# A change to a kernel

A Trainium2 kernel in Tile. Each change is traced through the code before it is run; then its result is given, and at the end why.

## The inputs

From the reference program:

~~~python
D_MODEL = 1024
BATCH = 1
SEQ = 512
DEPTH = 1
CHUNK = 64
MIX_WIDTH = D_MODEL
CONV_W = MIX_WIDTH // 2
LRU_W = MIX_WIDTH - CONV_W
N_CONV_HEADS = 8
N_LRU_HEADS = 8
CONV_HD = CONV_W // N_CONV_HEADS
LRU_HD = LRU_W // N_LRU_HEADS
SHORT_CONV_K = 3
LRU_CONV_K = 4
LRU_C = 8.0
N_IN = 3 * CONV_W + 2 * LRU_W
PEER_HEADS = 8
PEER_TOPK = 16
N_KEYS = 128
N_EXPERTS = N_KEYS * N_KEYS
PEER_DK = 128
PEER_DK_HALF = PEER_DK // 2
PEER_BLOCK = 128
EPS = 1e-6
MIX_WIDTH_2 = D_MODEL
MOBA_WIDTH = MIX_WIDTH_2 // 2
MOBA_HEAD_DIM = 64
MOBA_HEADS = MOBA_WIDTH // MOBA_HEAD_DIM
MOBA_BLOCK = 256
MOBA_TOPK = 3
QUERY_CHUNK = 128
GDN_WIDTH = MIX_WIDTH_2 - MOBA_WIDTH
GDN_HEAD_DIM = 128
GDN_HEADS = GDN_WIDTH // GDN_HEAD_DIM
GDN_CONV = 4
GDN_CHUNK = 64
IN_SPLITS = (MOBA_WIDTH,) * 4 + (GDN_WIDTH,) * 4 + (GDN_HEADS, GDN_HEADS)
IN_WIDTH = sum(IN_SPLITS)
RMS_EPS = 1e-6
NEG_INF = -1e30
_drawn_inputs = setup_inputs
def setup_inputs(seed=0):
    out = dict(first_inputs(seed))
    for name, value in second_inputs(seed + 1).items():
        if name != "x":
            out[name + "_2"] = value
    return out
def setup_inputs(seed=0):
    import zlib
    import numpy as np
    out = dict(_drawn_inputs(seed))
    spreads = {}
    factors = {'norm1_g': 3.989, 'b_r': 8.0, 'b_i': 8.0, 'gn_a': 7.615, 'gn_b': 7.588, 'norm2_g': 5.241}
    for name, (base, spread) in spreads.items():
        noise = np.random.default_rng([zlib.crc32(name.encode()), seed]).standard_normal(out[name].shape)
        drawn = base * np.exp(spread * noise) if base else spread * noise
        out[name] = __import__('jax').numpy.asarray(drawn.astype(out[name].dtype))
    for name, factor in factors.items():
        out[name] = (out[name] * factor).astype(out[name].dtype)
    return out
~~~

## The kernel

This version passes the check below. Parts that the changes do not touch are left out, as marked.

~~~python
import math
from contextlib import ExitStack
import numpy as np
import concourse.bass as bass
import concourse.tile as tile
from concourse import mybir
F32 = mybir.dt.float32
F32R = mybir.dt.float32r
F16 = mybir.dt.float16
I32 = mybir.dt.int32
U32 = mybir.dt.uint32
AF = mybir.ActivationFunctionType
OP = mybir.AluOpType
AX = mybir.AxisListType
PSUM = bass.MemoryType.PSUM
DRAM = bass.MemoryType.DRAM
P = 128
T = 512
D = 1024
KC = 8
NK = 128
HP = 8
TK = 16
TD = 384
GT = 32
# ... lines 26 to 28 left out
OG = 8
WRAW = 2
GRATE = 2.36
GRATE2 = 1.5
EPS = 1e-6
BIG = 1e30
GSCALE = 2.0 ** 14
# ... lines 36 to 42 stand in the diff
    _COLS[_name] = (_n, _n + _w)
    _n += _w
NCOLS = _n
# ... lines 46 to 50 left out
NCA = _n
# ... lines 52 to 56 left out
NCB = _n
def _shape_constants():
    p = np.arange(P)
    ca = np.zeros((P, NCA), np.float32)
    ca[:, slice(*_CA["ident"])] = np.eye(P)
    ca[:, slice(*_CA["ones"])] = 1.0
    same = (p[:, None] // 64) == (p[None, :] // 64)
    ca[:, slice(*_CA["blk64"])] = same
    ca[:, slice(*_CA["iota"])] = p[None, :]
    cs = np.zeros((P, 32 + 4 * P), np.float32)
# ... lines 67 to 71 left out
    cb = np.zeros((P, NCB), np.float32)
# ... lines 73 to 88 left out
def _split(k, src, H, L, ecopy="act", esub="pool"):
    nc = k.nc
    if ecopy == "act":
        nc.scalar.activation(out=H, in_=src, func=AF.Copy)
    else:
        nc.vector.tensor_copy(out=H, in_=src)
    eng = nc.vector if esub == "dve" else nc.gpsimd
    eng.tensor_tensor(out=L, in0=src, in1=H.bitcast(F32), op=OP.subtract)
def _mm3(k, ps, lH, lL, rH, rL, start, stop):
    nc = k.nc
# ... lines 99 to 109 stand in the diff
            self.split()
        return self.parts.pop(0)
# ... lines 112 to 118 stand in the diff
        H = k.wp.tile([P, KC, P], F32R, name="wH", tag="wH", bufs=2)
        L = k.wp.tile([P, KC, P], F32R, name="wL", tag="wL", bufs=2)
        _split(k, self.raw.pop(0), H, L)
        if self.srcs:
            self.load()
        self.parts.append((H, L))
def _token_sums(k, pps, groups, tag, bufs):
    nc = k.nc
    ps = pps.tile([P, T], F32, name="ps_ts", tag=tag, bufs=bufs)
    for i, sq in enumerate(groups):
        for tb in range(4):
            for m, q in enumerate(sq):
                nc.tensor.matmul(out=ps[:, i * 4 + tb:i * 4 + tb + 1], lhsT=q[:, tb * P:(tb + 1) * P],
                                 rhs=k.ones[:, 0:1], start=m == 0, stop=m == len(sq) - 1)
    return ps[:, 0:4 * len(groups)]
def _rstd(k, out, src, scale):
    k.nc.scalar.activation(out=out, in_=src, func=AF.Sqrt, scale=scale, bias=k.eps)
    k.nc.vector.reciprocal(out=out, in_=out)
def _row_of(k, pool, pps, vals, tag, bufs):
    nc = k.nc
    dg = pool.tile([P, 4, P], F32, name="dg", tag="dg", bufs=2)
    nc.vector.tensor_tensor(out=dg, in0=k.ident.rearrange("p (o n) -> p o n", o=1).broadcast_to([P, 4, P]),
                            in1=vals.rearrange("p (b o) -> p b o", o=1).broadcast_to([P, 4, P]), op=OP.mult)
    ps = pps.tile([P, T], F32, name="ps_row", tag=tag, bufs=bufs)
    nc.tensor.matmul(out=ps, lhsT=k.ones, rhs=dg.rearrange("p a b -> p (a b)"), start=True, stop=True)
    return ps
# ... lines 145 to 167 left out
def _phase1(k):
    nc, tc, I = k.nc, k.tc, k.I
    with tc.tile_pool(name="p1", bufs=1, reuse_waits="tile") as p1, \
         tc.tile_pool(name="ps1", bufs=1, space=PSUM, reuse_waits="tile") as pps:
        def tile_(name, tag, bufs, shape=(P, T), dt=F32):
            return p1.tile(list(shape), dt, name=name, tag=tag, bufs=bufs)
        def bank(tag, bufs, shape=(P, T)):
            return pps.tile(list(shape), F32, name="ps_" + tag, tag=tag, bufs=bufs)
        c1 = p1.tile([1, D], F32, name="c1")
        nc.sync.dma_start(out=c1, in_=I["c"].rearrange("(o d) -> o d", o=1))
        xT = p1.tile([P, KC, T], F32, name="xT")
# ... lines 179 to 181 left out
        cb = p1.tile([P, D], F32, name="cb")
# ... lines 183 to 186 left out
        def ada(s, dc):
            w = tile_("wada", "wada", 3, (P, D))
            nc.sync.dma_start(out=w, in_=I["wada"][s * 8 + dc])
            o = k.ada[:, s * 8 + dc:s * 8 + dc + 1]
            nc.vector.scalar_tensor_tensor(out=w, in0=w, scalar=1.0, in1=cb, op0=OP.mult, op1=OP.mult, accum_out=o)
            return o
        def ada_group(s):
            for dc in range(KC):
                ada(s, dc)
# ... lines 196 to 240 stand in the diff
        nc.vector.tensor_scalar(out=nkc, in0=kc_, scalar1=-1.0, scalar2=None, op0=OP.mult)
        cs = p1.tile([P, 32 + 4 * P], F32, name="cs")
        nc.sync.dma_start(out=cs, in_=I["cs"])
        sel = cs[:, 0:32].rearrange("p (j h) -> p j h", h=8)
        selT = cs[0:8, 32:].rearrange("p (j c) -> p j c", c=P)
        wri = p1.tile([P, 2, 4, P], F32, name="wri")
        nc.sync.dma_start(out=wri, in_=I["wri"])
        def zchunk(m):
            H, L = k.weights.get()
            ps = bank("zp", 4)
            for kc in range(KC):
                _mm3(k, ps, H[:, kc, :], L[:, kc, :], hH[:, kc, :], hL[:, kc, :], kc == 0, kc == KC - 1)
            return ps
        def pad(n):
            t = tile_("pad", "pad", 2, (P, 3 + T))
            nc.vector.memset(t[:, 0:n], 0.0)
            return t
        def conv(o, src, n, w, j, bias):
# ... lines 259 to 262 left out
            else:
                nc.vector.tensor_scalar(out=o, in0=src[:, n:n + T], scalar1=wc(n), scalar2=None, op0=OP.mult)
            for i in range(n - 1, -1, -1):
# ... lines 266 to 276 stand in the diff
            xc.append(conv(tile_("xc", "xc", 4), xp, 3, "conv_b", j, k.col("conv_b_b", j, 1)))
        for j in range(4):
            for g, lst, b in ((0, rr, "b_r"), (1, ii, "b_i")):
# ... lines 280 to 286 left out
            tt.append(tile_("th", "th", 4))
# ... lines 288 to 292 left out
            nc.vector.scalar_tensor_tensor(out=tt[j], in0=a2, scalar=1.0, in1=tt[j], op0=OP.add, op1=OP.mult)
        for j in range(4):
            nc.scalar.activation(out=tt[j], in_=tt[j], func=AF.Sqrt)
# ... lines 296 to 306 stand in the diff
            cp = pad(2)
            nc.vector.tensor_tensor(out=cp[:, 2:2 + T], in0=gc[j], in1=ps, op=OP.mult)
            cv.append(conv(gc[j], cp, 2, "conv_a", j, None))
        sh2 = ada_group(3)
        yH = tile_("yH", "yH", 1, (P, KC, T), F32R)
        yL = tile_("yL", "yL", 1, (P, KC, T), F32R)
        def headnorm(ys, gname, m0):
            ps = bank("np", 2)
            for j, y in enumerate(ys()):
                sq = tile_("sq", "sq", 2)
# ... lines 317 to 340 left out
        headnorm(branch_b, "gn_b", 4)
        headnorm(branch_a, "gn_a", 0)
# ... lines 343 to 349 stand in the diff
            ps = bank("zp", 4)
            for n, kc in enumerate((4, 5, 6, 7, 0, 1, 2, 3)):
                _mm3(k, ps, H[:, kc, :], L[:, kc, :], yH[:, kc, :], yL[:, kc, :], n == 0, n == KC - 1)
# ... lines 353 to 362 stand in the diff
            t, sh = xa[dc], sh2[:, dc:dc + 1]
            H = k.h2H[:, dc, :]
# ... lines 365 to 404 left out
    def small(name, dt=F32):
        return pool.tile([P, HP, TK], dt, name=name, tag=name, bufs=1)
# ... lines 407 to 419 left out
    for a, b, off, name in ((fl[0], fl[1], -12.0, "sel1"), (fl[2], fl[3], 0.0, "sel2")):
# ... lines 421 to 437 left out
def _peer(k, psum):
    nc, tc, I = k.nc, k.tc, k.I
    sb = ExitStack()
    pa = sb.enter_context(tc.tile_pool(name="pa", bufs=1, reuse_waits="tile"))
    rctx = ExitStack()
    pr = rctx.enter_context(tc.tile_pool(name="pr", bufs=1, side="right", reuse_waits="tile"))
    psS = psum.enter_context(tc.tile_pool(name="psS", bufs=2, space=PSUM, reuse_waits="tile"))
# ... lines 445 to 452 left out
        H, L = k.weights.get()
        ps = psS.tile([P, TD], F32, name="psS", tag="S")
        for kc in range(KC):
# ... lines 456 to 468 left out
    with ExitStack() as bctx:
        pb = bctx.enter_context(tc.tile_pool(name="pb", bufs=1, reuse_waits="tile"))
        psX = bctx.enter_context(tc.tile_pool(name="psX", bufs=6, space=PSUM, reuse_waits="tile"))
# ... lines 472 to 481 left out
                s = pq.tile([P, 2 * NK], F32, name="sc", tag="sc", bufs=3)
# ... lines 483 to 488 left out
        pq = qctx.enter_context(tc.tile_pool(name="pq", bufs=1, reuse_waits="tile"))
# ... lines 490 to 492 left out
        for kc in range(KC):
# ... lines 494 to 503 left out
            sk = pq.tile([P, 2 * NK], F32, name="sk", tag="sk", bufs=2)
# ... lines 505 to 512 left out
        po = bctx.enter_context(tc.tile_pool(name="po", bufs=1, reuse_waits="tile"))
# ... lines 514 to 525 left out
        def spread(b, iT, gHL):
            for gq in range(P // GT):
                st = po.tile([P, NK, GT], F32, name="st", tag="st", bufs=2)
                for to in range(GT // OG):
# ... lines 530 to 537 left out
                    for n, eng in ((0, nc.vector), (1, nc.gpsimd if to % 2 else nc.vector)):
                        o = po.tile([P, NK, OG], F16, name="ohB", tag="ohB%d" % n, bufs=2)
                        last = eng.tensor_tensor(out=o, in0=E, in1=bc(gHL[:, n, :]), op=OP.mult)
# ... lines 541 to 553 left out
        r1 = route(1)
        r2 = route(2)
        spread(1, *r1)
        r3 = route(3)
# ... lines 558 to 561 left out
    pc = sb.enter_context(tc.tile_pool(name="pc", bufs=1, reuse_waits="tile"))
    psV = psum.enter_context(tc.tile_pool(name="psV", bufs=1, space=PSUM, reuse_waits="tile"))
    pv = [[psV.tile([P, 512], F32, name="pv%d%d" % (b, h)) for h in range(2)] for b in range(3)]
# ... lines 565 to 572 left out
        for hf in range(2):
# ... lines 574 to 586 left out
        row = k.px.tile([P, D], F32, name="row", tag="row", bufs=4)
# ... lines 588 to 600 left out
            k.acc0 = k.px.tile([P, D], F32, name="acc0")
# ... lines 602 to 607 left out
    for c in range(NK):
# ... lines 609 to 617 left out
        r3 = r.rearrange("p (g t) -> p g t", t=GT)
# ... lines 619 to 642 left out
        elif c == 4:
# ... lines 644 to 646 left out
            k.px = k.ctx.enter_context(tc.tile_pool(name="px", bufs=1, side="right", reuse_waits="tile"))
# ... lines 648 to 652 left out
    k.xT = []
    for i in range(4):
        o = k.px.tile([P, 2, T], F32, name="x2T", tag="row", bufs=4)
        nc.sync.dma_start(out=o, in_=k.x1d[2 * i:2 * i + 2].rearrange("a p t -> p a t"))
        k.xT += [o[:, 0, :], o[:, 1, :]]
    sb.close()
# ... lines 659 to 671 stand in the diff
    wt = p4.tile([P, KC, 8], F32, name="wt")
    nc.sync.dma_start(out=wt, in_=I["wtail"])
# ... lines 674 to 692 stand in the diff
        return pps.tile(list(shape), F32, name="ps_" + name, tag=tag, bufs={"pp": 2, "ps": 3, "pa": 2, "po": 1}[tag])
    def rstd(out, src, scale):
        _rstd(k, out, src, scale)
    def row_of(vals):
        return _row_of(k, p4, pps, vals, "ps", 3)
    def row_sb(vals, name):
        ps = row_of(vals)
        o = p4.tile([P, T], F32, name=name)
        nc.scalar.activation(out=o, in_=ps, func=AF.Copy)
        return o
    fp = small("fp", 8)
    nc.vector.tensor_tensor(out=fp, in0=fg, in1=pre, op=OP.mult)
    two = p4.tile([P, KC, 2], F32, name="two")
# ... lines 706 to 712 stand in the diff
        ps = bank("pt", "pa", (P, 4, P))
        for b in range(4):
# ... lines 715 to 721 left out
        sq = tile_("sq", "tmp", 3)
        nc.scalar.activation(out=sq, in_=x, func=AF.Square)
        for (H, L), ps in zip(first, kq):
# ... lines 725 to 728 left out
    sums = bank("sumT", "ps", (P, 4, 2))
    for tb in range(4):
        nc.tensor.matmul(out=sums[:, tb, :], lhsT=s2[0:2, tb * P:(tb + 1) * P], rhs=k.ident[0:2, 0:2],
                         start=True, stop=True)
    r1, r2, m3 = small("r1", 4), small("r2", 4), small("m3", 4)
    rstd(r1, sums[:, :, 0], 1.0 / D)
    nc.vector.tensor_tensor(out=m3, in0=r1, in1=r1, op=OP.mult)
    nc.vector.tensor_tensor(out=m3, in0=m3, in1=sums[:, :, 1], op=OP.mult)
# ... lines 737 to 749 stand in the diff
        return ps
    ps = bank("gates", "pa")
    for kc in range(KC):
# ... lines 753 to 756 left out
    ps = bank("gatesT", "ps", (P, 4, 8))
    for tb in range(4):
# ... lines 759 to 771 left out
    ps = bank("gc", "ps", (P, 32))
# ... lines 773 to 778 left out
    def qkv(m, n, tag, bufs):
        ps = kq.pop(0) if kq else proj(m)
        xp = tile_("xp", "xp", 2, (P, 3 + T))
        nc.vector.memset(xp[:, 0:3], 0.0)
        nc.vector.tensor_tensor(out=xp[:, 3:], in0=ps, in1=row2, op=OP.mult)
        o = tile_(tag, tag, bufs)
        wc = lambda i: k.col("conv2", i * 12 + n, 1)
        nc.scalar.activation(out=o, in_=xp[:, 3:3 + T], func=AF.Copy, scale=wc(3))
        for i in (2, 1, 0):
# ... lines 788 to 793 stand in the diff
    idb = k.ident.rearrange("p (o n) -> p o n", o=1).broadcast_to([P, 4, P])
    flat = lambda t: t.rearrange("p a b -> p (a b)")
    hcols = lambda t, h: t[:, h * 4:h * 4 + 4]
# ... lines 797 to 807 stand in the diff
    def gram(a, b):
        ps = pps.tile([P, 4, P], F32, name="ps_gr", tag="ps", bufs=3)
        for tb in range(4):
# ... lines 811 to 820 stand in the diff
            o = tile_("sq", "tmp", 3)
            nc.scalar.activation(out=o, in_=t, func=AF.Square)
            sq.append([o])
        rkq = p4.tile([P, 8], F32, name="rkq", tag="rkq", bufs=2)
        rstd(rkq, _token_sums(k, pps, sq, "ps", 3), 1.0)
        rk, rq = rkq[:, 0:4], rkq[:, 4:8]
        nc.vector.tensor_scalar(out=rq, in0=rq, scalar1=128.0 ** -0.5, scalar2=None, op0=OP.mult)
        sc = p4.tile([P, 3, 4], F32, name="ksc", tag="ksc", bufs=2)
        brk, bek, kdk = sc[:, 0, :], sc[:, 1, :], sc[:, 2, :]
# ... lines 830 to 836 stand in the diff
        row = row_of(hcols(gcum, h))
        e = tile_("eR", "eR", 2)
# ... lines 839 to 841 left out
        for tb in range(4):
# ... lines 843 to 854 left out
        X = tile_("X", "X", 2, (P, 4, P))
        XT = tile_("XT", "XT", 2, (P, 4, P))
        for n in range(6):
            AM = tile_("AM", "AM", 2, (P, 4, P))
# ... lines 859 to 865 stand in the diff
            ps = mm4(AM, X)
            P1 = tile_("P1", "P1", 2, (P, 4, P))
# ... lines 868 to 873 left out
            else:
                ps2 = mm4(P1, XT)
            nc.vector.tensor_tensor(out=XT, in0=XT, in1=ps2, op=OP.subtract)
# ... lines 877 to 884 stand in the diff
        inT.append(it_)
        nc.vector.tensor_tensor(out=q, in0=q, in1=e, op=OP.mult)
        yield
        ps = tokmajor(kT)
# ... lines 889 to 895 left out
        ps = tokmajor(vT)
        nc.vector.tensor_tensor(out=vb, in0=ps, in1=bc(hcols(beta, h)), op=OP.mult)
        nc.scalar.activation(out=u_all[:, :, h, :], in_=mm4(XT, vb), func=AF.Copy)
# ... lines 899 to 955 stand in the diff
            off = hh * 64
            rows = slice(off, off + 64)
            slope = 2.0 ** -(h + 1)
            pr = []
            for qb in range(4):
# ... lines 961 to 964 left out
                lg = tile_("lg", "lg", 5)
                nc.vector.scalar_tensor_tensor(out=lg[:, 0:nk], in0=C["alibi"][:, 384 - qb * P:512], scalar=slope,
                                               in1=ps[:, 0:nk], op0=OP.mult, op1=OP.add)
                mx = p4.tile([P, 2], F32, name="mx", tag="mx", bufs=6)
                nc.vector.tensor_reduce(out=mx[:, 0:1], in_=lg[:, 0:nk], axis=AX.X, op=OP.max)
                nc.vector.tensor_scalar(out=mx[:, 0:1], in0=mx[:, 0:1], scalar1=-1.0, scalar2=None, op0=OP.mult)
                nc.scalar.activation(out=lg[:, 0:nk], in_=lg[:, 0:nk], func=AF.Exp, bias=mx[:, 0:1],
                                     accum_out=mx[:, 1:2])
# ... lines 973 to 978 stand in the diff
                for qb in range(kb, 4):
                    nc.tensor.transpose(ps[:, (qb - kb) * P:(qb - kb + 1) * P], pr[qb][:, kb * P:(kb + 1) * P], k.ident)
                pT = tile_("pT", "pT", 3)
                if kb % 2:
                    nc.vector.tensor_copy(out=pT[:, 0:nq], in_=ps[:, 0:nq])
                else:
# ... lines 985 to 1038 stand in the diff
    k.nc, k.tc, k.I, k.O, k.upto = nc, tc, I, O, upto
    with ExitStack() as ctx:
        k.ctx = ctx
        cp = ctx.enter_context(tc.tile_pool(name="const", bufs=1))
        k.wp = ctx.enter_context(tc.tile_pool(name="wp", bufs=1))
# ... lines 1044 to 1050 stand in the diff
        cols = cp.tile([P, NCOLS], F32, name="cols")
        nc.sync.dma_start(out=cols, in_=I["cols"])
        k.vrows = I["vR"].rearrange("a b d -> (a b) d")
        k.ada = cp.tile([P, 48], F32, name="ada")
        k.ident = ca[:, slice(*_CA["ident"])]
        k.ones = ca[:, slice(*_CA["ones"])]
# ... lines 1057 to 1060 left out
        def col(name, i=0, n=None):
            a, b = _COLS[name]
            return cols[:, a + i:(b if n is None else a + i + n)]
        k.col = col
        k.neglam = cp.tile([P, 4], F32, name="neglam")
        nc.vector.tensor_scalar(out=k.neglam, in0=col("lam"), scalar1=-1.0, scalar2=None, op0=OP.mult)
        def new_hid():
# ... lines 1068 to 1082 stand in the diff
            nc.sync.dma_start(out=O["h2H"], in_=k.h2H.bitcast(F32))
            nc.sync.dma_start(out=O["h2L"], in_=k.h2L.bitcast(F32))
            nc.sync.dma_start(out=O["x1"], in_=k.x1d)
# ... lines 1086 to 1088 left out
        pv = _peer(k, psum)
        _mixer2(k, psum, pv)
def layout(inp):
    a = {n: np.asarray(v) for n, v in inp.items()}
    f = np.ascontiguousarray
    z = {}
    tiles = lambda w: f(w.reshape(KC, P, -1, P).transpose(2, 1, 0, 3))
    colv = lambda v: v.reshape(-1, P).T
# ... lines 1097 to 1108 stand in the diff
            o = (h % 2) * 64
            wri[o:o + 64, g, h // 2, o:o + 64] = a[n][0, h]
    z["wri"] = wri
    sk = np.zeros((P, HP, 2 * NK), np.float32)
# ... lines 1113 to 1118 left out
    z["uT"] = f(eu.reshape(NK, NK, KC, P).transpose(1, 3, 2, 0))
    z["vR"] = f(ev.reshape(NK, NK, D).transpose(1, 0, 2))
    cols = np.zeros((P, NCOLS), np.float32)
# ... lines 1122 to 1131 stand in the diff
    put("conv_b", colv(a["conv_b_w"][0].reshape(-1)))
    put("conv2", colv(a["conv_w_2"][0].reshape(-1)))
    put("gdn_norm", colv(a["gdn_norm_w_2"][0]))
    put("a_log", np.repeat(a["a_log_2"][0], 4)[None, :])
    put("dt_bias", np.repeat(a["dt_bias_2"][0], 4)[None, :])
# ... lines 1137 to 1153 stand in the diff
~~~

## The check

Each version is built for the chip and then run in the instruction-level simulator with its race detector on. The run must end, and the outputs must be finite and agree with the reference within bounds. A version can fail by a data race, a semaphore race, a deadlock, NaN or inf, wrong values, a read of memory that it has not written, or a refusal by the build. The simulator fills memory that was never written with NaN and refuses most reads of bytes that still belong to an earlier tile. Tile gives a tile its slot at its first write; tiles of one tag take their slots in the order in which the code first writes them, while other ready work may be reordered; a deadlock over slots is found when the kernel is built.

## Change 1, to the kernel above

~~~diff
--- before.py
+++ after.py
@@ -36,7 +36,7 @@
 _COLS = {}
 _n = 0
 for _name, _w in (
-    ("b_ada", 48), ("norm1_g", 8), ("norm2_g", 8), ("final_g", 8), ("pre", 8), ("post", 8),
+    ("b_ada", 48), ("norm1_g", 8), ("norm2_g", 8), ("final_g", 8), ("pre", 8),
     ("conv_a", 12), ("conv_b", 16), ("conv_b_b", 4), ("b_r", 4), ("b_i", 4), ("lam", 4),
     ("gn_a", 4), ("gn_b", 4), ("conv2", 48), ("gdn_norm", 1), ("a_log", 16), ("dt_bias", 16),
 ):
@@ -99,11 +99,20 @@
     nc.tensor.matmul(out=ps, lhsT=lH, rhs=rH, start=start, stop=False)
     nc.tensor.matmul(out=ps, lhsT=lH, rhs=rL, start=False, stop=False)
     nc.tensor.matmul(out=ps, lhsT=lL, rhs=rH, start=False, stop=stop)
+VTB = 2
+NACT = 8
+PLAN = [(16, 8), (16, 40), (24, 60)]
+REC = []
+RECMODE = False
+ORDER = [20, 16, 24, 21, 17, 25, 22, 18, 26, 23, 19, 27] + [a * 4 + j for j in range(4) for a in range(4)] + [28, 29, 30, 31]
 class _Weights:
     def __init__(self, k, srcs):
-        self.k, self.srcs, self.raw, self.parts = k, srcs, [], []
-    def get(self):
+        self.k, self.srcs, self.raw, self.parts, self.n = k, srcs, [], [], 0
+    def get(self, m=None):
         k = self.k
+        if m is not None:
+            REC.append(m)
+            if not RECMODE: assert ORDER[len(REC) - 1] == m
         while self.srcs and len(self.raw) < 2:
             self.load()
         while self.raw and len(self.parts) < 2:
@@ -112,7 +121,9 @@
     def load(self):
         k = self.k
         t = k.wp.tile([P, KC, P], F32, name="wraw", tag="wraw", bufs=WRAW)
-        k.nc.sync.dma_start(out=t, in_=self.srcs.pop(0))
+        eng = k.nc.scalar if self.n < NACT else k.nc.sync
+        self.n += 1
+        eng.dma_start(out=t, in_=self.srcs.pop(0))
         self.raw.append(t)
     def split(self):
         k = self.k
@@ -196,45 +207,39 @@
             o = k.ada[:, s * 8:s * 8 + 8]
             nc.vector.tensor_tensor(out=o, in0=o, in1=k.col("b_ada", s * 8, 8), op=OP.add)
             return o
-        def rms_row(ps):
-            o = tile_("rrow", "rrow", 1)
-            _rstd(k, o, ps, 1.0 / D)
-            return o
-        def add_square(ps, dc):
-            sq = tile_("sq", "sq", 2)
+        sqs = []
+        def add_square(dc):
+            sq = tile_("sq8", ("th", "gc")[dc // 4], 4)
             nc.scalar.activation(out=sq, in_=xT[:, dc, :], func=AF.Square)
-            nc.tensor.matmul(out=ps, lhsT=k.ones, rhs=sq, start=dc == 0, stop=dc == KC - 1)
-        sq = []
+            sqs.append(sq)
+            if dc:
+                nc.vector.tensor_tensor(out=sqs[0], in0=sqs[0], in1=sq, op=OP.add)
+        def rms_row():
+            r = tile_("rms", "rms", 2, (P, 4))
+            _rstd(k, r, _token_sums(k, pps, [[sqs[0]]], "np", 2), 1.0 / D)
+            sqs.clear()
+            return _row_of(k, p1, pps, r, "np", 2)
         for dc in range(KC):
-            sq.append(tile_("sq8", ("th", "gc")[dc // 4], 4))
-            nc.scalar.activation(out=sq[dc], in_=xT[:, dc, :], func=AF.Square)
-            if dc:
-                nc.vector.tensor_tensor(out=sq[0], in0=sq[0], in1=sq[dc], op=OP.add)
-        ps = bank("np", 2)
-        nc.tensor.matmul(out=ps, lhsT=k.ones, rhs=sq[0], start=True, stop=True)
-        row = rms_row(ps)
+            add_square(dc)
+        row = rms_row()
         hH, hL = k.new_hid()
         A1 = p1.tile([P, 8], F32, name="A1")
-        W4H = tile_("W4H", "yH", 1, (P, 4, KC, P), F32R)
-        W4L = tile_("W4L", "yL", 1, (P, 4, KC, P), F32R)
-        xn = []
-        for dc in range(KC):
-            o = tile_("xn", ("gate0", "gate1")[dc // 4], 4)
-            nc.vector.tensor_tensor(out=o, in0=xT[:, dc, :], in1=row, op=OP.mult)
-            xn.append(o)
+        first = [bank(*b) for b in (("zp", 4),) * 4 + (("np", 2),) * 2 + (("gp", 2),) * 2]
         for dc in range(KC):
             sc, sh = ada(1, dc), ada(0, dc)
-            if dc % 2 == 0:
-                raw = k.wp.tile([P, KC, P], F32, name="wraw", tag="wraw", bufs=WRAW)
-                nc.sync.dma_start(out=raw, in_=I["w_in"][12 + dc // 2])
-                _split(k, raw, W4H[:, dc // 2], W4L[:, dc // 2])
             nc.vector.tensor_tensor(out=sc, in0=sc, in1=k.col("b_ada", 8 + dc, 1), op=OP.add)
             nc.vector.tensor_tensor(out=sh, in0=sh, in1=k.col("b_ada", dc, 1), op=OP.add)
             A = A1[:, dc:dc + 1]
             nc.vector.scalar_tensor_tensor(out=A, in0=sc, scalar=1.0, in1=k.col("norm1_g", dc, 1),
                                            op0=OP.add, op1=OP.mult)
-            nc.vector.tensor_scalar(out=xn[dc], in0=xn[dc], scalar1=A, scalar2=sh, op0=OP.mult, op1=OP.add)
-            _split(k, xn[dc], hH[:, dc, :], hL[:, dc, :])
+            t = tile_("xn", ("gate0", "gate1")[dc // 4], 4)
+            with tc.issue_after(mod.ins) if dc else ExitStack():
+                nc.vector.tensor_tensor(out=t, in0=xT[:, dc, :], in1=row, op=OP.mult)
+            mod = nc.vector.tensor_scalar(out=t, in0=t, scalar1=A, scalar2=sh, op0=OP.mult, op1=OP.add)
+            _split(k, t, hH[:, dc, :], hL[:, dc, :])
+            H, L = k.weights.get()
+            for j in range(8):
+                _mm3(k, first[j], H[:, j, :], L[:, j, :], hH[:, dc, :], hL[:, dc, :], dc == 0, dc == KC - 1)
         kc_ = _softplus(k, p1, k.neglam, 4, "lru_k")
         nc.vector.tensor_scalar(out=kc_, in0=kc_, scalar1=8.0, scalar2=None, op0=OP.mult)
         nkc = p1.tile([P, 4], F32, name="nkc")
@@ -266,11 +271,11 @@
                 nc.vector.scalar_tensor_tensor(out=o, in0=src[:, i:i + T], scalar=wc(i), in1=o,
                                                op0=OP.mult, op1=OP.add)
             return o
-        xr = [bank("zp", 4) for j in range(4)]
-        for kc in range(KC):
-            for j in range(4):
-                _mm3(k, xr[j], W4H[:, j, kc, :], W4L[:, j, kc, :], hH[:, kc, :], hL[:, kc, :], kc == 0, kc == KC - 1)
-        xc, rr, ii, tt, aa = [], [], [], [], []
+        xr = first[0:4]
+        xc, rr, ii, tt, aa, gc = [], [], [], [], [], []
+        for j in range(4):
+            gc.append(tile_("gcv", "gc", 4))
+            nc.scalar.activation(out=gc[j], in_=first[4 + j], func=AF.Copy)
         for j in range(4):
             xp = pad(3)
             nc.scalar.activation(out=xp[:, 3:], in_=xr[j], func=AF.Copy)
@@ -296,11 +301,7 @@
             nc.vector.tensor_tensor(out=ii[j], in0=ii[j], in1=tt[j], op=OP.mult)
             nc.vector.tensor_tensor_scan(out=xc[j], data0=aa[j], data1=ii[j], initial=0.0, op0=OP.mult, op1=OP.add)
         hs = xc
-        gc, cv = [], []
-        for j in range(4):
-            ps = zchunk(4 + j)
-            gc.append(tile_("gcv", "gc", 4))
-            nc.scalar.activation(out=gc[j], in_=ps, func=AF.Copy)
+        cv = []
         g1 = ada_group(2)
         for j in range(4):
             ps = zchunk(8 + j)
@@ -343,7 +344,6 @@
         sc2 = ada_group(4)
         A2 = p1.tile([P, 8], F32, name="A2")
         nc.vector.scalar_tensor_tensor(out=A2, in0=sc2, scalar=1.0, in1=k.col("norm2_g"), op0=OP.add, op1=OP.mult)
-        sums = bank("np", 2)
         xa = []
         for m in range(KC):
             H, L = k.weights.get()
@@ -353,10 +353,10 @@
             nc.vector.scalar_tensor_tensor(out=xT[:, m, :], in0=ps, scalar=g1[:, m:m + 1], in1=xT[:, m, :],
                                            op0=OP.mult, op1=OP.add)
             nc.sync.dma_start(out=k.x1d[m], in_=xT[:, m, :])
-            add_square(sums, m)
+            add_square(m)
             xa.append(tile_("xa", ("gate0", "gate1")[m // 4], 4))
             nc.scalar.activation(out=xa[m], in_=xT[:, m, :], func=AF.Copy, scale=A2[:, m:m + 1])
-        row = rms_row(sums)
+        row = rms_row()
         k.h2H, k.h2L = k.new_hid()
         parts = []
         for dc in range(KC):
@@ -659,13 +659,26 @@
     return pv
 def _mixer2(k, psum, pv):
     nc, tc, I = k.nc, k.tc, k.I
-    ctx = ExitStack()
-    p4 = ctx.enter_context(tc.tile_pool(name="p4", bufs=1, reuse_waits="tile"))
+    ctx, c4 = ExitStack(), ExitStack()
+    p4 = c4.enter_context(tc.tile_pool(name="p4", bufs=1, reuse_waits="tile"))
     def tile_(name, tag, bufs, shape=(P, T), dt=F32):
         return p4.tile(list(shape), dt, name=name, tag=tag, bufs=bufs)
     def small(name, n=16):
         return p4.tile([P, n], F32, name=name)
     xT = k.xT
+    g2 = k.ada[:, 40:48]
+    fg, pre = k.col("final_g"), k.col("pre")
+    tok = [[]]
+    tok[0] = [k.acc0[:, 0:512], k.acc0[:, 512:1024]]
+    for b in range(3):
+        tok.append([])
+        for h in range(2):
+            o = tile_("ptok", *(("kT", 4), ("kT", 4), ("vT", 2))[b])
+            if h == 0:
+                nc.scalar.activation(out=o, in_=pv[b][h], func=AF.Copy)
+            else:
+                nc.vector.tensor_copy(out=o, in_=pv[b][h])
+            tok[-1].append(o)
     cb = p4.tile([P, NCB], F32, name="cb4")
     nc.sync.dma_start(out=cb, in_=I["cb"])
     C = {n: cb[:, slice(*v)] for n, v in _CB.items()}
@@ -674,19 +687,6 @@
     wtH = p4.tile([P, KC, 8], F32R, name="wtH")
     wtL = p4.tile([P, KC, 8], F32R, name="wtL")
     _split(k, wt, wtH, wtL)
-    g2 = k.ada[:, 40:48]
-    fg, pre, post = k.col("final_g"), k.col("pre"), k.col("post")
-    tok = [[]]
-    tok[0] = [k.acc0[:, 0:512], k.acc0[:, 512:1024]]
-    for b in range(3):
-        tok.append([])
-        for h in range(2):
-            o = tile_("ptok", ("X", "XT", "AM")[b], 2)
-            if h == 0:
-                nc.scalar.activation(out=o, in_=pv[b][h], func=AF.Copy)
-            else:
-                nc.vector.tensor_copy(out=o, in_=pv[b][h])
-            tok[-1].append(o)
     psum.close()
     pps = ctx.enter_context(tc.tile_pool(name="ps4", bufs=1, space=PSUM, reuse_waits="tile"))
     def bank(name, tag, shape=(P, T)):
@@ -706,7 +706,7 @@
     nc.vector.memset(two, 1.0)
     nc.vector.tensor_tensor(out=two[:, :, 1], in0=fg, in1=fg, op=OP.mult)
     hH, hL = k.new_hid()
-    first = [k.weights.get() for m in range(2)]
+    first = [k.weights.get(m) for m in (20, 16)]
     kq = [bank("p", "pp") for m in range(2)]
     sums = bank("sums", "po")
     for dc in range(KC):
@@ -737,13 +737,8 @@
     rstd(r2, m3, 1.0 / D)
     nc.vector.tensor_tensor(out=r2, in0=r2, in1=r1, op=OP.mult)
     row2 = row_sb(r2, "row2")
-    row1 = row_sb(r1, "row1")
-    def spill_x3():
-        for dc in range(KC):
-            nc.gpsimd.tensor_tensor(out=xT[dc], in0=xT[dc], in1=row1, op=OP.mult)
-            nc.sync.dma_start(out=k.x3d[dc], in_=xT[dc])
     def proj(m, tag="pp"):
-        H, L = k.weights.get()
+        H, L = k.weights.get(m)
         ps = bank("p", tag)
         for kc in range(KC):
             _mm3(k, ps, H[:, kc, :], L[:, kc, :], hH[:, kc, :], hL[:, kc, :], kc == 0, kc == KC - 1)
@@ -788,6 +783,14 @@
             nc.vector.scalar_tensor_tensor(out=o, in0=xp[:, i:i + T], scalar=wc(i), in1=o, op0=OP.mult, op1=OP.add)
         nc.scalar.activation(out=o, in_=o, func=AF.Silu)
         return o
+    for tb in range(4):
+        for hf in range(2):
+            ps = bank("x2", "pa", (P, 4, P))
+            for j in range(4):
+                nc.tensor.transpose(ps[:, j, :], xT[hf * 4 + j][:, tb * P:(tb + 1) * P], k.ident)
+            o = tile_("x3", "lg", 5)
+            nc.scalar.activation(out=o, in_=ps.rearrange("p a b -> p (a b)"), func=AF.Copy, scale=r1[:, tb:tb + 1])
+            nc.sync.dma_start(out=k.x3d[tb, :, hf * T:(hf + 1) * T], in_=o)
     u_all = p4.tile([P, 4, 4, P], F32, name="u_all")
     glc = p4.tile([P, 4, 8], F32, name="glc")
     nwT, kdec, inT, qT = [], [], [], []
@@ -797,11 +800,11 @@
     def mm4(lhsT, rhs):
         ps = pps.tile([P, 4, P], F32, name="ps_inv", tag="ps", bufs=3)
         for tb in range(4):
-            nc.tensor.matmul(out=ps[:, tb, :], lhsT=lhsT[:, tb, :], rhs=rhs if rhs is k.ident else rhs[:, tb, :],
+            nc.tensor.matmul(out=ps[:, tb, :], lhsT=lhsT[:, tb, :], rhs=rhs[:, tb, :],
                              start=True, stop=True)
         return ps
-    def tokmajor(src):
-        ps = pps.tile([P, 4, P], F32, name="ps_tm", tag="ps", bufs=3)
+    def tokmajor(src, tag="ps"):
+        ps = bank("tm", tag, (P, 4, P))
         for tb in range(4):
             nc.tensor.transpose(ps[:, tb, :], src[:, tb * P:(tb + 1) * P], k.ident)
         return ps
@@ -811,10 +814,13 @@
             bs = slice(tb * P, (tb + 1) * P)
             nc.tensor.matmul(out=ps[:, tb, :], lhsT=a[:, bs], rhs=b[:, bs], start=True, stop=True)
         return ps
-    def delta_inputs(h):
+    def delta_inputs(h, ins):
         kT = qkv(20 + h, 4 + h, "kT", 4)
+        yield
         q = qkv(16 + h, h, "qT", 4)
-        vT = qkv(24 + h, 8 + h, "vT", 2)
+        yield
+        vT = qkv(24 + h, 8 + h, "vT", VTB)
+        yield
         qT.append(q)
         sq = []
         for t in (kT, q):
@@ -830,7 +836,8 @@
         nc.vector.tensor_tensor(out=brk, in0=hcols(beta, h), in1=rk, op=OP.mult)
         nc.vector.tensor_tensor(out=bek, in0=brk, in1=hcols(egc, h), op=OP.mult)
         nc.vector.tensor_tensor(out=kdk, in0=hcols(kds, h), in1=rk, op=OP.mult)
-        return kT, q, vT, rk, rq, brk, bek, kdk
+        ins.append((h, kT, q, vT, rk, rq, brk, bek, kdk))
+        yield
     def delta_head(h, kT, q, vT, rk, rq, brk, bek, kdk):
         def bc(t):
             return t.rearrange("p (b o) -> p b o", o=1).broadcast_to([P, 4, P])
@@ -859,7 +866,7 @@
             mb = C["MbT"][:, n * P:(n + 1) * P].rearrange("p (o n) -> p o n", o=1).broadcast_to([P, 4, P])
             nc.gpsimd.tensor_tensor(out=AM, in0=AT, in1=mb, op=OP.mult)
             if n == 0:
-                nc.vector.tensor_tensor(out=X, in0=idb, in1=mm4(AM, k.ident), op=OP.subtract)
+                nc.vector.tensor_tensor(out=X, in0=idb, in1=tokmajor(flat(AM)), op=OP.subtract)
                 nc.vector.tensor_tensor(out=XT, in0=idb, in1=AM, op=OP.subtract)
                 yield
                 continue
@@ -877,8 +884,6 @@
             yield
         nc.vector.tensor_tensor(out=q, in0=q, in1=row_of(rq), op=OP.mult)
         yield
-        if h == 0:
-            spill_x3()
         ik = k.px.tile([P, 2, 4, P], F32, name="ik", tag="row", bufs=4)
         it_ = ik[:, 0]
         nc.vector.tensor_tensor(out=it_, in0=gram(kT, q), in1=dec, op=OP.mult)
@@ -899,57 +904,61 @@
         w = tile_("nwT", "nwT", 4, (P, 4, P))
         nc.scalar.activation(out=w, in_=mm4(kbe, XT), func=AF.Copy, scale=-1.0)
         nwT.append(flat(w))
-    def in_step(*gens):
-        gens = list(gens)
-        while gens:
-            gens = [g for g in gens if next(g, gens) is not gens]
-    for pair in ((0, 1), (2, 3)):
-        ins = [delta_inputs(h) for h in pair]
-        in_step(*[delta_head(h, *i) for h, i in zip(pair, ins)])
-    S = tile_("S", "AM", 2, (P, 4, P))
-    nc.vector.memset(S, 0.0)
-    for n in range(8):
-        tb, off = n // 2, (n % 2) * 64
-        rows, cs = slice(off, off + 64), slice(n * 64, n * 64 + 64)
-        ps = pps.tile([P, 4, P], F32, name="ps_w", tag="ps", bufs=3)
-        for h in range(4):
-            nc.tensor.matmul(out=ps[rows, h, :], lhsT=nwT[h][:, cs], rhs=S[:, h, :], start=True, stop=True)
-        vn = tile_("vn", "P1", 2, (P, 4, P))
-        nc.vector.tensor_tensor(out=vn[rows], in0=u_all[rows, tb, :, :], in1=ps[rows], op=OP.add)
-        ps = pps.tile([P, 4, P], F32, name="ps_s", tag="ps", bufs=3)
-        for h in range(4):
-            nc.tensor.matmul(out=ps[:, h, :], lhsT=kdec[h][rows, tb, :], rhs=vn[rows, h, :], start=True, stop=True)
-        if n < 7:
-            S2 = tile_("S", "AM", 2, (P, 4, P))
+    azs, yv = [], []
+    def recurrence():
+        S = tile_("S", "AM", 2, (P, 4, P))
+        nc.vector.memset(S, 0.0)
+        for n in range(8):
+            tb, off = n // 2, (n % 2) * 64
+            rows, cs = slice(off, off + 64), slice(n * 64, n * 64 + 64)
+            ps = pps.tile([P, 4, P], F32, name="ps_w", tag="ps", bufs=3)
             for h in range(4):
-                nc.vector.scalar_tensor_tensor(out=S2[:, h, :], in0=S[:, h, :], scalar=glc[:, h, n:n + 1],
-                                               in1=ps[:, h, :], op0=OP.mult, op1=OP.add)
-        po = pps.tile([P, 4, 64], F32, name="ps_oT", tag="ps", bufs=3)
-        for h in range(4):
-            nc.tensor.matmul(out=po[:, h, :], lhsT=S[:, h, :], rhs=qT[h][:, cs], start=True, stop=False)
-            nc.tensor.matmul(out=po[:, h, :], lhsT=vn[rows, h, :], rhs=inT[h][rows, tb, off:off + 64],
-                             start=False, stop=True)
-        for h in range(4):
-            nc.scalar.activation(out=qT[h][:, cs], in_=po[:, h, :], func=AF.Copy)
-        S = S2
-    oT = qT
-    yv = []
+                nc.tensor.matmul(out=ps[rows, h, :], lhsT=nwT[h][:, cs], rhs=S[:, h, :], start=True, stop=True)
+            yield
+            vn = tile_("vn", "P1", 2, (P, 4, P))
+            nc.vector.tensor_tensor(out=vn[rows], in0=u_all[rows, tb, :, :], in1=ps[rows], op=OP.add)
+            ps = pps.tile([P, 4, P], F32, name="ps_s", tag="ps", bufs=3)
+            for h in range(4):
+                nc.tensor.matmul(out=ps[:, h, :], lhsT=kdec[h][rows, tb, :], rhs=vn[rows, h, :], start=True, stop=True)
+            if n < 7:
+                S2 = tile_("S", "AM", 2, (P, 4, P))
+                for h in range(4):
+                    nc.vector.scalar_tensor_tensor(out=S2[:, h, :], in0=S[:, h, :], scalar=glc[:, h, n:n + 1],
+                                                   in1=ps[:, h, :], op0=OP.mult, op1=OP.add)
+            yield
+            po = bank("o", "ps", (P, 4, P))
+            for h in range(4):
+                nc.tensor.matmul(out=po[rows, h, :], lhsT=qT[h][:, cs], rhs=S[:, h, :], start=True, stop=False)
+                nc.tensor.matmul(out=po[rows, h, :], lhsT=inT[h][rows, tb, off:off + 64], rhs=vn[rows, h, :],
+                                 start=False, stop=True)
+            o = u_all[:, tb, :, :]
+            nc.scalar.activation(out=o[rows], in_=po[rows], func=AF.Copy)
+            if off:
+                sq = tile_("sq", "tmp", 3, (P, 4, P))
+                nc.scalar.activation(out=sq, in_=o, func=AF.Square)
+                ss = p4.tile([P, 4], F32, name="ss", tag="ss", bufs=2)
+                nc.vector.tensor_reduce(out=ss, in_=sq, axis=AX.X, op=OP.add)
+                rstd(ss, ss, 1.0 / P)
+                nc.vector.tensor_tensor(out=o, in0=o, op=OP.mult,
+                                        in1=ss.rearrange("p (h o) -> p h o", o=1).broadcast_to([P, 4, P]))
+            S = S2
+            yield
     def attention(j):
         aq, ak = tile_("aq", "aq", 2), tile_("ak", "ak", 2)
         nc.vector.scalar_tensor_tensor(out=aq, in0=proj(j), scalar=0.125, in1=row2, op0=OP.mult, op1=OP.mult)
+        yield
         nc.vector.tensor_tensor(out=ak, in0=proj(4 + j), in1=row2, op=OP.mult)
-        H, L = k.weights.get()
-        ps = pps.tile([P, 4, P], F32, name="ps_v", tag="pp", bufs=2)
-        for tb in range(4):
-            bs = slice(tb * P, (tb + 1) * P)
-            for kc in range(KC):
-                _mm3(k, ps[:, tb, :], hH[:, kc, bs], hL[:, kc, bs], H[:, kc, :], L[:, kc, :], kc == 0, kc == KC - 1)
+        yield
+        vT = tile_("vT", "tmp", 3)
+        nc.vector.tensor_tensor(out=vT, in0=proj(8 + j), in1=row2, op=OP.mult)
+        yield
         av = tile_("av", "av", 2, (P, 4, P))
-        for tb in range(4):
-            nc.scalar.activation(out=av[:, tb, :], in_=ps[:, tb, :], func=AF.Copy, scale=r2[:, tb:tb + 1])
+        nc.scalar.activation(out=av, in_=tokmajor(vT, "pa"), func=AF.Copy)
+        yield
         az = tile_("az", "az", 4)
         nc.vector.tensor_tensor(out=az, in0=proj(12 + j), in1=row2, op=OP.mult)
         nc.scalar.activation(out=az, in_=az, func=AF.Silu)
+        yield
         po = pps.tile([P, T], F32, name="ps_ao", tag="po", bufs=1)
         for hh in range(2):
             h = 2 * j + hh
@@ -973,6 +982,7 @@
                 nc.vector.reciprocal(out=mx[:, 1:2], in_=mx[:, 1:2])
                 nc.vector.tensor_scalar(out=lg[:, 0:nk], in0=lg[:, 0:nk], scalar1=mx[:, 1:2], scalar2=None, op0=OP.mult)
                 pr.append(lg)
+                yield
             for kb in range(4):
                 nq = (4 - kb) * P
                 ps = pps.tile([P, T], F32, name="ps_pT", tag="pa", bufs=2)
@@ -985,54 +995,105 @@
                     nc.scalar.activation(out=pT[:, 0:nq], in_=ps[:, 0:nq], func=AF.Copy)
                 nc.tensor.matmul(out=po[rows, kb * P:T], lhsT=av[:, kb, off:off + 64], rhs=pT[:, 0:nq],
                                  start=kb == 0, stop=kb == 3)
+                yield
         nc.vector.tensor_tensor(out=az, in0=az, in1=po, op=OP.mult)
-        yv.append(az)
-    for j in range(4):
-        attention(j)
-    sq = []
-    for h in range(4):
-        o = tile_("sq", "kT", 4)
-        nc.scalar.activation(out=o, in_=oT[h], func=AF.Square)
-        sq.append([o])
-    ro = small("ro")
-    rstd(ro, _token_sums(k, pps, sq, "ps", 3), 1.0 / P)
-    for h in range(4):
-        z = tile_("dz", "nwT", 4)
-        nc.vector.tensor_tensor(out=z, in0=proj(28 + h), in1=row2, op=OP.mult)
-        nc.scalar.activation(out=z, in_=z, func=AF.Silu)
-        nc.vector.scalar_tensor_tensor(out=oT[h], in0=oT[h], scalar=k.col("gdn_norm"), in1=row_of(hcols(ro, h)),
-                                       op0=OP.mult, op1=OP.mult)
-        nc.vector.tensor_tensor(out=z, in0=z, in1=oT[h], op=OP.mult)
-        yv.append(z)
+        azs.append(az)
+    zs = []
+    def gates_of_delta():
+        for h in range(4):
+            z = tile_("dz", ("X", "XT")[h // 2], 2)
+            nc.vector.tensor_tensor(out=z, in0=proj(28 + h), in1=row2, op=OP.mult)
+            nc.scalar.activation(out=z, in_=z, func=AF.Silu)
+            zs.append(z)
+            yield
+    yd = []
+    def gated_norm():
+        for h in range(4):
+            ps = bank("oT", "ps", (P, 4, P))
+            for tb in range(4):
+                nc.tensor.transpose(ps[:, tb, :], u_all[:, tb, h, :], k.ident)
+            z = zs[h]
+            nc.vector.scalar_tensor_tensor(out=z, in0=flat(ps), scalar=k.col("gdn_norm"), in1=z,
+                                           op0=OP.mult, op1=OP.mult)
+            yd.append(z)
+            yield
+    def chain(*gens):
+        for g in gens:
+            yield from g
+    def heads(ins):
+        gens = [delta_head(*i) for i in ins]
+        while gens:
+            gens = [g for g in gens if next(g, gens) is not gens]
+            yield
+    def weave(a, na, b, nb):
+        done = 0
+        for i in range(na):
+            next(a, None)
+            while (done + 1) * na <= (i + 1) * nb:
+                next(b, None)
+                done += 1
+    ins = [[], []]
+    for h in (0, 1):
+        for _ in delta_inputs(h, ins[0]):
+            pass
+    A = chain(heads(ins[0]), heads(ins[1]), recurrence())
+    B = chain(delta_inputs(2, ins[1]), delta_inputs(3, ins[1]), *[attention(j) for j in range(4)])
+    for na, nb in PLAN:
+        weave(A, na, B, nb)
+    for _ in A:
+        pass
+    G = chain(gates_of_delta(), gated_norm())
+    weave(B, 200, G, 10)
+    for _ in G:
+        pass
+    for az in azs:
+        ya = k.px.tile([P, 2, T], F32R, name="ya", tag="row", bufs=4)
+        _split(k, az, ya[:, 0, :], ya[:, 1, :])
+        yv.append((ya[:, 0, :], ya[:, 1, :]))
     yH, yL = k.new_hid()
-    for m, y in enumerate(yv):
+    for m, y in enumerate(yd):
         _split(k, y, yH[:, m, :], yL[:, m, :], "act", "dve" if m % 2 else "pool")
-    mixed, x3s = [], []
-    sums = bank("sums", "po")
-    for m in range(KC):
-        H, L = k.weights.get()
-        ps = pps.tile([P, T], F32, name="ps_m", tag="pp", bufs=2)
-        for kc in range(KC):
-            _mm3(k, ps, H[:, kc, :], L[:, kc, :], yH[:, kc, :], yL[:, kc, :], kc == 0, kc == KC - 1)
-        if m % 2 == 0:
-            mx = k.px.tile([P, 2, T], F32, name="mixed", tag="row", bufs=4)
-        o = mx[:, m % 2, :]
-        nc.scalar.activation(out=o, in_=ps, func=AF.Copy)
-        sq = tile_("sq", "tmp", 3)
-        nc.scalar.activation(out=sq, in_=ps, func=AF.Square)
-        nc.tensor.matmul(out=sums, lhsT=k.ones, rhs=sq, start=m == 0, stop=m == KC - 1)
-        mixed.append(o)
-        x3 = tile_("x3", *([("aq", 2)] * 2 + [("ak", 2)] * 2 + [("lg", 5)] * 4)[m])
-        nc.sync.dma_start(out=x3, in_=k.x3d[m])
-        nc.vector.tensor_scalar(out=x3, in0=x3, scalar1=fg[:, m:m + 1], scalar2=None, op0=OP.mult)
-        x3s.append(x3)
-    row = tile_("row3", "tmp", 3)
-    rstd(row, sums, 1.0 / D)
-    for m in range(KC):
-        o = mixed[m]
-        nc.vector.scalar_tensor_tensor(out=o, in0=o, scalar=post[:, m:m + 1], in1=row, op0=OP.mult, op1=OP.mult)
-        (nc.vector if m % 3 == 2 else nc.gpsimd).tensor_tensor(out=o, in0=o, in1=x3s[m], op=OP.add)
-        nc.sync.dma_start(out=k.O["outT"][m], in_=o)
+        yv.append((yH[:, m, :], yL[:, m, :]))
+    c4.close()
+    p5 = ctx.enter_context(tc.tile_pool(name="p5", bufs=1, reuse_waits="tile"))
+    Q = 2 * P
+    def wide(name, src):
+        t = p5.tile([P, D], F32, name=name)
+        nc.sync.dma_start(out=t, in_=src)
+        return t
+    post = wide("post", I["post"].partition_broadcast(P))
+    fgr = wide("fgr", I["final_g"].partition_broadcast(P))
+    x3 = [wide("x3_%d" % tb, k.x3d[tb]) for tb in range(4)]
+    for t in x3:
+        nc.vector.tensor_tensor(out=t, in0=t, in1=fgr, op=OP.mult)
+    mixed = [p5.tile([P, D], F32, name="mixed%d" % tb) for tb in range(4)]
+    ss = p5.tile([P, 4, 4], F32, name="ss")
+    r3 = p5.tile([P, 4], F32, name="r3")
+    for q in range(4):
+        acc = [bank("m", tag) for tag in (("ps", "ps", "ps", "po"), ("pp", "pp", "pa", "pa"))[q % 2]]
+        for hf in range(2):
+            H, L = (t.rearrange("p a b -> p (a b)").rearrange("p (k c) -> p k c", c=Q) for t in k.weights.get())
+            for tb in range(4):
+                bs = slice(tb * P, (tb + 1) * P)
+                for n in range(4):
+                    yH, yL = yv[4 * hf + n]
+                    _mm3(k, acc[tb][:, 0:Q], yH[:, bs], yL[:, bs], H[:, n, :], L[:, n, :],
+                         hf == 0 and n == 0, hf == 1 and n == 3)
+        for tb in range(4):
+            ps = acc[tb][:, 0:Q]
+            sq = p5.tile([P, Q], F32, name="sq", tag="sq", bufs=2)
+            nc.scalar.activation(out=sq, in_=ps, func=AF.Square, accum_out=ss[:, tb, q:q + 1])
+            nc.vector.tensor_tensor(out=mixed[tb][:, q * Q:(q + 1) * Q], in0=ps, in1=post[:, q * Q:(q + 1) * Q],
+                                    op=OP.mult)
+            if q == 3:
+                r = r3[:, tb:tb + 1]
+                nc.vector.tensor_reduce(out=r, in_=ss[:, tb, :], axis=AX.X, op=OP.add)
+                rstd(r, r, 1.0 / D)
+                for hf in range(2):
+                    cs = slice(hf * T, (hf + 1) * T)
+                    o = mixed[tb][:, cs]
+                    nc.vector.scalar_tensor_tensor(out=o, in0=o, scalar=r, in1=x3[tb][:, cs], op0=OP.mult, op1=OP.add)
+                    nc.sync.dma_start(out=k.O["out"][tb * P:(tb + 1) * P, cs], in_=o)
     ctx.close()
 def build(nc, tc, I, O, upto=9):
     k = _K()
@@ -1044,7 +1105,7 @@
         hid = ctx.enter_context(tc.tile_pool(name="hid", bufs=1, side="right"))
         dr = ctx.enter_context(tc.tile_pool(name="dr", bufs=1, space=DRAM))
         k.dr = dr
-        k.x3d = dr.tile([KC, P, T], F32, name="x3d")
+        k.x3d = dr.tile([4, P, D], F32, name="x3d")
         k.x1d = dr.tile([KC, P, T], F32, name="x1d")
         ca = cp.tile([P, NCA], F32, name="ca")
         nc.sync.dma_start(out=ca, in_=I["ca"])
@@ -1068,15 +1129,9 @@
             return (hid.tile([P, KC, T], F32R, name="hidH", tag="hidH"),
                     hid.tile([P, KC, T], F32R, name="hidL", tag="hidL"))
         k.new_hid = new_hid
-        order = []
-        for h in range(4):
-            order += [20 + h, 16 + h, 24 + h]
-        for j in range(4):
-            order += [j, 4 + j, 8 + j, 12 + j]
-        order += range(28, 32)
-        k.weights = _Weights(k, [I["w_in"][m] for m in (4, 5, 6, 7, 8, 9, 10, 11, 16, 17, 18, 19, 0, 1, 2, 3)]
+        k.weights = _Weights(k, [I["w_in0"][kc] for kc in range(KC)] + [I["w_in"][m] for m in range(12)]
                              + [I["w_out"][m] for m in range(KC)] + [I["w_q"][h] for h in range(HP)]
-                             + [I["uT"][c] for c in range(NK)] + [I["w_in2"][m] for m in order]
+                             + [I["uT"][c] for c in range(NK)] + [I["w_in2"][m] for m in ORDER]
                              + [I["w_out2"][m] for m in range(KC)])
         _phase1(k)
         if upto == 1:
@@ -1097,12 +1152,14 @@
     z["xT"] = f(a["x"][0].T.reshape(KC, P, T).transpose(1, 0, 2))
     z["c"] = f(a["c"][0])
     z["wada"] = f(a["w_ada"][0].T.reshape(48, P, D))
-    z["w_in"] = tiles(a["w_in"][0])
+    w = a["w_in"][0]
+    z["w_in0"] = f(np.concatenate([w[:, 1536:2048], w[:, 512:1024]], 1).reshape(KC, P, KC, P))
+    z["w_in"] = tiles(np.concatenate([w[:, 1024:1536], w[:, 2048:2560], w[:, 0:512]], 1))
     z["w_out"] = tiles(a["w_out"][0])
     z["w_q"] = tiles(a["w_q"][0])
     z["w_in2"] = tiles(a["w_in_2"][0][:, :4096])
     z["wtail"] = f(a["w_in_2"][0][:, 4096:].reshape(KC, P, 8).transpose(1, 0, 2))
-    z["w_out2"] = tiles(a["w_out_2"][0])
+    z["w_out2"] = f(a["w_out_2"][0].reshape(2, 4, P, 4, 2 * P).transpose(3, 0, 2, 1, 4).reshape(KC, P, KC, P))
     wri = np.zeros((P, 2, 4, P), np.float32)
     for g, n in ((0, "w_r"), (1, "w_i")):
         for h in range(8):
@@ -1122,10 +1179,12 @@
     def put(name, v):
         cols[:, slice(*_COLS[name])] = v
     put("b_ada", colv(a["b_ada"][0]))
-    for n, s in (("norm1_g", "norm1_g"), ("norm2_g", "norm2_g"), ("pre", "norm_pre_w_2"), ("post", "norm_post_w_2"),
+    for n, s in (("norm1_g", "norm1_g"), ("norm2_g", "norm2_g"), ("pre", "norm_pre_w_2"),
                  ("conv_b_b", "conv_b_b"), ("lam", "lru_lambda"), ("gn_a", "gn_a"), ("gn_b", "gn_b")):
         put(n, colv(a[s][0]))
     put("final_g", colv(a["final_g"]))
+    z["final_g"] = f(a["final_g"])
+    z["post"] = f(a["norm_post_w_2"][0])
     put("b_r", colv(a["b_r"][0].reshape(-1)))
     put("b_i", colv(a["b_i"][0].reshape(-1)))
     put("conv_a", colv(a["conv_a_w"][0].reshape(-1)))
@@ -1137,17 +1196,16 @@
     z["cols"] = cols
     z["ca"], z["cb"], z["cs"] = _shape_constants()
     return z
-_INS = ("xT", "c", "wada", "w_in", "w_out", "w_q", "w_in2", "wtail", "w_out2", "wri", "sk", "uN", "uT", "vR",
-        "cols", "ca", "cb", "cs")
+_INS = ("xT", "c", "wada", "w_in0", "w_in", "w_out", "w_q", "w_in2", "wtail", "w_out2", "wri", "sk", "uN", "uT", "vR",
+        "cols", "ca", "cb", "cs", "final_g", "post")
 def kernel(**inputs):
     import concourse.bacc as bacc
     from concourse.bass_utils import run_bass_kernel_spmd
     z = layout(inputs)
     nc = bacc.Bacc("TRN2", target_bir_lowering=False, num_devices=1)
     I = {n: nc.dram_tensor(n, z[n].shape, mybir.dt.from_np(z[n].dtype), kind="ExternalInput").ap() for n in _INS}
-    O = {"outT": nc.dram_tensor("outT", (KC, P, T), F32, kind="ExternalOutput").ap()}
+    O = {"out": nc.dram_tensor("out", (T, D), F32, kind="ExternalOutput").ap()}
     with tile.TileContext(nc, schedule_with_timeline_sim=True) as tc:
         build(nc, tc, I, O)
     r = run_bass_kernel_spmd(nc, [z], core_ids=[0])
-    o = r.results[0]["outT"]
-    return np.ascontiguousarray(o.reshape(D, T).T)[None]
+    return r.results[0]["out"][None]
~~~

### Trace

1. The diff, in order.
   - `_COLS` loses `post`.
   - Weight loader: `NACT`, `PLAN`, `REC`, `ORDER`; `get(m)` asserts the order; the first 8 `wraw` loads go on `nc.scalar`.
   - Phase 1: squares in tags `th`/`gc`; `rms_row` now returns a PSUM row in tag `np`; eight banks `first` (zp 4, np 2, gp 2) accumulate over dc; `W4H`/`W4L` go; `gc` is copied from `first[4:8]`.
   - Mixer 2: `ptok` in kT/vT, x3 spilled token-major, generators woven, recurrence output token-major into `u_all`, new p5 epilogue.
   - Host: `w_in0`, `w_in`, `w_out2`, `post`, `final_g`, `out`.

2. Phase 1 weights. `w_in0` concatenates columns 1536:2048 and 512:1024, reshaped to [kc, p, j, c]. `H[:, j, :]` is then output chunk j for K-chunk kc: j 0..3 are old chunks 12..15 (`xr`), j 4..7 are old 4..7 (`gc`). The remaining 12 are old 8..11, 16..19, 0..3, in the order of the removed list. Values agree.

3. `rms_row`. `_token_sums` gives [tokens, 4], `_rstd` a [P,4], and `_row_of` spreads it through ident and ones. `sqs.clear()` follows the matmuls that read `sqs[0]`. The late use takes th for m 0..3 and gc for 4..7, whose earlier tiles are finished. The second `row` reader lies in left-out lines, so its engine cannot be checked; the first is `nc.vector`, which may read PSUM.

4. Can `first` deadlock with `row`? The np tag has 2 slots: `ps_ts`, `ps_row`. `first[4]` takes the freed ts slot; `first[5]` needs the slot of `row`, read until `t` of dc=7. The dc=0 matmul into `first[5]` is therefore held until then.
   - Does dc=7's `t` need PE? Its tiles are in gate0/gate1, 4+4 slots, all distinct. `issue_after(mod.ins)` orders it only after the previous `mod` on Vector. `sc` and `sh` come from wada DMAs and Vector.
   - Weight tile 2 needs a wH slot held by the dc=0 matmuls, so its split is held too. Loads: the get at dc=0 reaches load 3, dc=4 reaches load 7, dc=5 puts load 8 on sync. Load 8 waits for split 6, hence for PE, with wada DMAs for dc 6 and 7 behind it in code. Having no slot, it is not ready; ready wada loads may be placed ahead. The row is released and PE goes on. No cycle.

5. Banks in phase 1: each open group has its own bank, so one group's start does not clear another's bits, which is the hazard of the Trainium skill's PSUM page. 4+2+2 is 8 banks.

6. Mixer 2 start. Six `ptok` tiles take kT 4 and vT 2; they are read in the dc loop before `qkv` reuses those tags. x3: transposes of `xT` chunks give [token, feature], scaled by `r1[:, tb]`, into `x3d[tb, :, hf*512:]`. All of `xT` is read before `ik` takes `row` slots in code order.

7. Order of weights. Gets: 20, 16, then 24, 21, 17, 25. B gives 22, 18, 26, 23, 19, 27, then j, 4+j, 8+j, 12+j per attention. Does G start 28 too early? B has 4+4 yields for the inputs and 5+8+8 = 21 per attention, 92 in all. PLAN gives B 8+40+60 = 108 steps, so B is exhausted before `weave(B, 200, G, 10)`. The assertion holds for one build. `REC` is never cleared, so a second build in the same process would index past 32; the printed `kernel` builds once.

8. Does `heads(ins[1])` start with both entries? B appends at its 4th and 8th steps. With (16, 8), B step s follows A step 2s, so both exist after A step 16. `heads(ins[0])` must take at least 16 rounds. Printed yields: 6 in the n loop, one after rq, one after q*e, that is 8, plus those in lines 843 to 854, 868 to 873, 889 to 895, which are left out. One extra in each of five later n passes gives 13. The recurrence has 8*3 = 24 yields, exactly the last PLAN entry, which suggests 16 per pair. The left-out lines decide this; nothing printed contradicts it.

9. Slots under the weave. vT has 2 slots; vT(2) is coded about A step 6, while vT(0) is read at the end of head 0. vT(2) waits and holds an xp; q(3) then waits on xp and holds a pp. Head 0 uses neither xp nor pp.
   - ps tag: `_token_sums` of head 2 comes after A step 8; it needs kT(2) and q(2) only. Its bank stays held while `rkq` (2 slots) waits for head 0's `rq`. Two ps slots remain for A, whose printed uses hold at most two.
   - Head 3's sums come at B step 8, after A step 16; their bank waits for the `rkq` slots of heads 0 and 1, whose `rq` is read before that. No cycle.

10. Recurrence. `po[rows, h]` = qT.T S + inT.T vn: lhsT `inT[h][rows, tb, off:off+64]` has K=64, M=64, rhs `vn[rows, h]`; out is [time, dv], as intended. Each h group closes before the next starts in that bank. `u_all[rows, tb]` is overwritten after `vn` has read those rows; at n odd both halves exist, so `sq` reads no unwritten row. `gated_norm` transposes back to [dv, time] after A is drained.

11. Attention: v is projected feature-major, times `row2`, transposed in `pa`; this equals the old token scale by r2. `tokmajor(flat(AM))` equals the removed product with ident.

12. Epilogue. `w_out2` is [q, hf, p, n, c]; the view splits 1024 into 4 by 256. `yv` 0..3 are attention, 4..7 delta, matching the rows of hf 0 and 1. `ya` fills 4 row slots after the ik tiles' last readers; `yH` follows the last `proj`. Even q uses ps 3 + po 1, odd q pp 2 + pa 2: eight banks. p5 holds ten 4 KiB tiles in p4's freed room; the waits follow tile tracking. `ss` columns 0..3 are written before the q=3 reduce. `post` and `final_g` are in both `z` and `_INS`.

13. Weighing. No printed line gives wrong values, an illegal operand or an unordered access. The riskiest new access is the dc=0 matmul into `first[5]`, closed by the slot wait on `row`, whose last reader (`t`, dc=7) needs only Vector and wada loads. Residual doubt sits in the yield count of `delta_head` and the engine reading the second `row`. The forecast is a pass.

Verdict before the run: it passes the check (chance of passing: 77 in 100).

### Result

The version passed the check.

## Why change 1 passed

A near version deadlocked:

~~~text
DeadlockException: Deadlock detected!
Tile pad_557 (needed by I-558, InstMemset from kernel.py::260) is waiting for a slot of tag 'pad' (without tag= or offset=, a tile's tag is its name) of pool 'p1' (bufs=2); all of that tag's slots are held by pad_541, pad_549.
Tile wraw_214 (needed by I-215, InstDMACopy from kernel.py::124) is waiting for a slot of tag 'wraw' (without tag= or offset=, a tile's tag is its name) of pool 'wp' (bufs=2); all of that tag's slots are held by wraw_164, wraw_170.
[cut]
~~~

From that version to this one:

~~~diff
--- before.py
+++ after.py
@@ -101,5 +101,5 @@
     nc.tensor.matmul(out=ps, lhsT=lL, rhs=rH, start=False, stop=stop)
 VTB = 2
-AHEAD = 1
+NACT = 8
 PLAN = [(16, 8), (16, 40), (24, 60)]
 REC = []
@@ -108,5 +108,5 @@
 class _Weights:
     def __init__(self, k, srcs):
-        self.k, self.srcs, self.raw, self.parts, self.loads = k, srcs, [], [], []
+        self.k, self.srcs, self.raw, self.parts, self.n = k, srcs, [], [], 0
     def get(self, m=None):
         k = self.k
@@ -122,5 +122,7 @@
         k = self.k
         t = k.wp.tile([P, KC, P], F32, name="wraw", tag="wraw", bufs=WRAW)
-        self.loads.append(k.nc.sync.dma_start(out=t, in_=self.srcs.pop(0)))
+        eng = k.nc.scalar if self.n < NACT else k.nc.sync
+        self.n += 1
+        eng.dma_start(out=t, in_=self.srcs.pop(0))
         self.raw.append(t)
     def split(self):
@@ -225,6 +227,5 @@
         first = [bank(*b) for b in (("zp", 4),) * 4 + (("np", 2),) * 2 + (("gp", 2),) * 2]
         for dc in range(KC):
-            with tc.issue_after(k.weights.loads[min(dc + AHEAD, len(k.weights.loads) - 1)].ins) if dc > 1 else ExitStack():
-                sc, sh = ada(1, dc), ada(0, dc)
+            sc, sh = ada(1, dc), ada(0, dc)
             nc.vector.tensor_tensor(out=sc, in0=sc, in1=k.col("b_ada", 8 + dc, 1), op=OP.add)
             nc.vector.tensor_tensor(out=sh, in0=sh, in1=k.col("b_ada", dc, 1), op=OP.add)
~~~

The easiest place to break is the cycle through `row`. `_token_sums` and `_row_of` fill both `np` slots, so `first[5]` waits for the slot of `row`, which is read up to `t` of dc=7. Until then the dc=0 matmuls stay incomplete and hold their `wH`/`wL` slot. Split 2 therefore waits, and load 4 waits for the `wraw` slot that split 2 frees.

The version passes because the chain to `t` of dc=7 needs no later weight load: `issue_after(mod.ins)` orders only Vector work, and plain `sc, sh = ada(1, dc), ada(0, dc)` leaves the `wada` loads free.

The near version put these loads behind `k.weights.loads[min(dc + AHEAD, ...)]`. With `AHEAD = 1`, dc=2 follows load 3, which can issue. At dc=3 they follow load 4. Then `mod` of dc=3, every later `t`, the release of `row`, the dc=0 matmuls, split 2 and load 4 form a ring. The message fits: `wraw_214` waits on `wraw_164` and `wraw_170`, likely load 4 behind raws 2 and 3. The `pad` wait is likely downstream.

The rule is from the code, the stated slot behaviour and the message: a forced edge must not point at a load whose slot depends on the work being held. `NACT` moves the first eight loads to `nc.scalar`; whether this is needed alone is not run.

On a chip. No chip run of this version is shown, and a pass in the simulator leaves that open.

The trace in hindsight. Step 4 decided it: it found that `first[5]` waits for `row`, and that dc=7's `t` needs only Vector and `wada` work. Its counts hold: the get at dc=0 reaches load 3, dc=4 load 7, dc=5 load 8. Step 7's 92 yields against 108 and step 12's ten tiles also recount.

One clause of step 9 overstates: `vT(2)` holds only one of the two `xp` slots, and `kT(3)` frees the other, so `q(3)` need not wait for head 0; its conclusion of no cycle stands.

Step 8 rested on left-out yields, step 3 on the unprinted second reader of `row`, and step 9 on printed `ps` uses only, with left-out lines between. The pass settles these doubts for the build and simulator. Step 4's claim that ready `wada` loads may go ahead of load 8 is borne out by the build.

To carry over. When DMA loads are given an issue-order edge behind a slot-waiting load, follow that slot through its split and matmuls to the PSUM slot they need, and check that releasing it does not require the ordered DMAs.
